# A change to a kernel

A Trainium2 kernel in raw Bass. Each change is traced through the code before it is run; then its result is given, and at the end why.

## The inputs

From the reference program:

~~~python
D_MODEL = 1024
BATCH = 1
SEQ = 256
DEPTH = 1
CONV_C = 1024
CONV_W = 31
FOX_HEADS = 16
FOX_HD = 64
FOX_W = FOX_HEADS * FOX_HD
Q_BLOCK = 128
IN_SPLITS = (CONV_C, CONV_C, FOX_W, FOX_W, FOX_W, FOX_HEADS, D_MODEL, D_MODEL)
IN_COLS = sum(IN_SPLITS)
PEER_HEADS = 8
PEER_NKEYS = 128
PEER_EXPERTS = PEER_NKEYS * PEER_NKEYS
PEER_DK = 256
PEER_TOPK = 16
PEER_CHUNK = 128
EPS = 1e-6
NEG = -1e30
MEM_LEN = 256
MIX_WIDTH = 768
N_BRANCHES = 3
RNN_BLOCKS = 8
RNN_BLOCK = MIX_WIDTH // RNN_BLOCKS
RNN_CONV = 4
LRU_C = 8.0
GLA_HEADS = 4
GLA_DK = MIX_WIDTH // 2 // GLA_HEADS
GLA_DV = MIX_WIDTH // GLA_HEADS
GLA_LOW_RANK = 16
GLA_NORMALIZER = 16.0
GLA_CHUNK = 64
MEM_HEADS = 4
MEM_HEAD_DIM = MIX_WIDTH // MEM_HEADS
D_FF = 3 * D_MODEL
FFN_CONV = 3
IN_SPLITS_2 = (MIX_WIDTH, GLA_HEADS * GLA_DK, GLA_HEADS * GLA_DK, GLA_HEADS * GLA_DV,
             GLA_HEADS * GLA_DV, GLA_LOW_RANK, MEM_HEADS * MEM_HEAD_DIM, N_BRANCHES * D_MODEL)
N_IN = sum(IN_SPLITS_2)
def setup_inputs(seed=0):
    out = dict(first_inputs(seed))
    for name, value in second_inputs(seed + 1).items():
        if name != "x":
            out[name + "_2"] = value
    return out
def setup_inputs(seed=0):
    import zlib
    import numpy as np
    out = dict(_drawn_inputs(seed))
    spreads = {}
    factors = {'norm_mix_2': 3.541,
     'rnn_conv_b_2': 23.264,
     'rg_b_a_2': 200.0,
     'rg_b_x_2': 64.0,
     'gla_b_decay_2': 21.751,
     'gla_norm_2': 8.0,
     'mem_norm_2': 8.0,
     'norm_ffn_2': 12.233,
     'ffn_conv_b_2': 24.776,
     'final_norm_2': 23.399}
    for name, (base, spread) in spreads.items():
        noise = np.random.default_rng([zlib.crc32(name.encode()), seed]).standard_normal(out[name].shape)
        drawn = base * np.exp(spread * noise) if base else spread * noise
        out[name] = __import__('jax').numpy.asarray(drawn.astype(out[name].dtype))
    for name, factor in factors.items():
        out[name] = (out[name] * factor).astype(out[name].dtype)
    return out
~~~

## The kernel

This version passes the check below. Parts that the changes do not touch are left out, as marked.

~~~python
from contextlib import ExitStack
import math
import numpy as np
import concourse.bass as bass
from concourse import mybir
F32 = mybir.dt.float32
F32R = mybir.dt.float32r
BF16 = mybir.dt.bfloat16
F16 = mybir.dt.float16
U32 = mybir.dt.uint32
ALU = mybir.AluOpType
ACT = mybir.ActivationFunctionType
AX = mybir.AxisListType
P = 128
T = 256
TT = T // P
D = 1024
KD = D // P
EPS = 1e-6
NEG = -1e30
TILE = 1024
# ... lines 22 to 28 left out
HEADS, HD = 16, 64
QB = T // P
PH, NK, DK, TOPK = 8, 128, 256, 16
# ... lines 32 to 41 left out
GH, GDK, GDV, LOW = 4, 96, 192, 16
GCHUNK = 64
NCH = T // GCHUNK
MH, MHD = 4, 192
# ... lines 46 to 71 left out
        self.index = index
        self.raw = raw
        self.bank = bank
        self.split = split
        self.landing = {}
        self.last = {}
        self.bank_use = 0
        self.tenant = 0
def plan_chunks():
    plan, order = {}, []
# ... lines 82 to 85 left out
        plan[name] = []
        for _ in range(count):
# ... lines 88 to 118 left out
    for name, count in (("zqk", 3), ("zv", 3), ("zmq", 3), ("gate0", 4), ("zg", 4), ("branch0", 4),
# ... lines 120 to 124 left out
def build(nc, t):
    plan, order = plan_chunks()
    ctx = ExitStack()
    with ctx:
# ... lines 129 to 132 left out
        gemm = [ctx.enter_context(nc.psum_tensor(f"gemm{i}", [P, 512], F32)) for i in range(BANKS)]
        aux = [ctx.enter_context(nc.psum_tensor(f"aux{i}", [P, 512], F32)) for i in range(4)]
        def pair(bank, rows=P):
            return bank[0:rows, :].rearrange("p (n t) -> p n t", n=2)
# ... lines 137 to 144 left out
        std = sb("std", [P, T])
        rstd = sb("rstd", [P, T])
        params = sb("params", [P, NPAR])
        ones = sb("ones", [P, P])
# ... lines 149 to 152 left out
        epsc = sb("epsc", [P, 1])
        root = sb("root", [P, 1])
# ... lines 155 to 170 left out
            def carve(*shape, rows=P, dt=F32):
                n = math.prod(shape) // (2 if dt in (BF16, F16) else 1)
                v = base[0:rows, at[0]:at[0] + n]
                at[0] += n
                assert at[0] <= base.shape[1], (at[0], shape)
                if dt != F32:
                    v = v.bitcast(dt)[:, 0:math.prod(shape)]
                names = "abcd"[:len(shape)]
                if len(shape) == 1:
                    return v
                return v.rearrange(f"p ({' '.join(names)}) -> p {' '.join(names)}",
                                   **dict(zip(names, shape)))
            return carve
        PROBS = 3
        CAUSAL = 3 * P
        carve = carver(big)
        PADC = CONV_W - 1
        sq = carve(KD, T)
        zc = carve(KD, PADC + T)
        zv = carve(KD, T)
        sig = carve(KD, T)
# ... lines 192 to 198 stand in the diff
        fc_part = carve(T, rows=HEADS, dt=BF16)
        mask = carve(CAUSAL)
        carve = carver(big, AFTER_X)
        p_sb = carve(PROBS, CAUSAL)
        pT_sb = carve(2, CAUSAL)
        q_odd = carve(KD, T)
        ob = carve(KD, T)
        x_sq = zv
        ga = carve(KD, T)
        gb = carve(KD, T)
        nmax, rsum, rrec = [carve(HEADS * QB) for _ in range(3)]
        act_peer = big[:, :].rearrange("p (i t) -> p i t", t=T)
        carve = carver(big, 64 * T)
# ... lines 212 to 225 left out
        carve = carver(small)
        e1T, e2T = [carve(T, dt=F16) for _ in range(2)]
# ... lines 228 to 236 left out
        carve = carver(big, KD * T)
# ... lines 238 to 256 left out
        lam = [carve(K96, rows=C96) for _ in range(7)]
        decay = carve(GH, NCH, rows=GDK)
        mnm, msum, mrec = [carve(MH * QB) for _ in range(3)]
# ... lines 260 to 262 left out
        carve = carver(big, AT_M)
# ... lines 264 to 266 left out
        carve = carver(big, AT_M + 5 * KD * T)
        out_c = carve(K96, T, rows=C96)
        carve = carver(big, AT_M + 2 * KD * T)
        spare = carve(2, KD, C96)
        carve = carver(big, 3 * KD * T)
        experts = carve(TT, D)
# ... lines 273 to 277 left out
        carve = carver(small)
# ... lines 279 to 284 left out
        carve = carver(big, KD * T)
        uc = carve(2, 2, T)
        ffg, ffp = [[aux[n + b][:, 0:T] for b in range(2)] for n in (0, 2)]
        carve = carver(big, AT_X)
# ... lines 289 to 340 left out
        def par(name, col=0, rows=P, n=1):
            c = PCOL[name] + col
            return params[0:rows, c:c + n]
        def by_k(tile, m, rows=P, n=KD):
# ... lines 345 to 347 left out
        def moved(eng, chunks):
            for b in sorted({c.bank for c in chunks}):
                eng.wait_ge(evacuated[b], max(c.bank_use for c in chunks if c.bank == b))
        def subtract(eng, c, it=None, tiles=(0, 1), n=TILE):
            for v in tiles:
# ... lines 353 to 359 left out
                if c.index in packed:
                    hi, lo = by_k(w_hi[v], P), by_k(w_lo[v], P)
                    eng.tensor_tensor(lo[:, :, 0:C96], by_k(raw[c.raw][v], C96), hi[:, :, 0:C96], ALU.subtract)
                    eng.tensor_tensor(lo[:, :, C96:P], spare_columns(packed[c.index][1] + v), hi[:, :, C96:P],
                                      ALU.subtract).then_inc(lo_ready[v], 1)
                    continue
                rows = tile_rows.get(c.index, P)
                eng.tensor_tensor(w_lo[v][0:rows, 0:n], raw[c.raw][v][0:rows, 0:n], w_hi[v][0:rows, 0:n],
                                  ALU.subtract).then_inc(lo_ready[v], 1)
        NARROW = {name: KD * C96 for name in ("zg",)}
        PACKED = ("mem_k", "z_rnn", "zqk", "zmq")
        SPILL = P - C96
# ... lines 372 to 387 left out
        def _(sp):
# ... lines 389 to 392 left out
            def load(c, v, src):
                last = c.last[v]
                if last is not None and last.split is not None:
                    sp.wait_ge(lo_ready[v], last.split + 1)
                elif last is not None:
                    sp.wait_ge(tile_done[v], last.index + 1)
                rows, n = src.shape
                sp.dma_start(raw[c.raw][v][0:rows, 0:n], src).then_inc(landed[c.raw][v], 16)
            def load_packed(name, c, v, n):
                s = PACKED.index(name)
                if n % 3 == 0:
                    if s:
                        last = plan[PACKED[s - 1]][(n + 2) // 2]
                        sp.wait_ge(lo_ready[n % 2], last.split + 1)
# ... lines 407 to 442 left out
        def _(pool):
            pool.memset(epsc[:, :], EPS).then_inc(consts, 1)
            pool.memset(ones[:, :], 1.0).then_inc(consts, 1)
# ... lines 446 to 454 left out
            pool.memset(fc_parts, 0.0).then_inc(consts, 1)
# ... lines 456 to 498 left out
        def _(pe):
            def product(c, m, it=None, x=(h_hi, h_lo), rows=P):
                for v in range(2):
                    product_tile(c, v, m, it, x, rows)
# ... lines 503 to 523 left out
            def paced_product(c, m, rounded, split, before, x=(h_hi, h_lo), step=2):
                bank_free(c)
                both = pair(gemm[c.bank], m)
# ... lines 527 to 553 left out
            def keep_warm(count):
                for _ in range(count):
# ... lines 556 to 567 left out
            def by_token(c, x=(h_hi, h_lo)):
                pe.wait_ge(evacuated[c.bank], c.bank_use - 1)
                def part(x, w, v, begins=False, ends=False):
                    for tt in range(TT):
                        for k in range(KD // 2):
                            mm = pe.matmul(pair(gemm[c.bank])[:, tt, :],
# ... lines 574 to 584 left out
            def sum_pair(i, n, src=sq, bank=aux[3]):
                pe.wait_ge(paired, 4 * i + n + 1)
                mm = pe.matmul(bank[:, 0:T], ones[:, :], src[:, 2 * n, :], start=(n == 0), stop=(n == 3),
# ... lines 588 to 590 left out
            def sum_squares(i, src=sq, bank=aux[3]):
# ... lines 592 to 596 left out
            keep_warm(NORM_WAIT)
            paced_product(order[0], P, h_rounded, h_split, 0)
            for c in order[1:plan["f"][0].index]:
                product(c, P)
            narrow(plan["f"][0], HEADS, sq)
            for c in plan["q"] + plan["k"]:
                product(c, P)
# ... lines 604 to 618 stand in the diff
                    pe.wait_ge(scores_moved, h - 1)
                q, bank = (q_odd if h % 2 else q_even), aux[h % 2]
                for qb, cols in enumerate((slice(0, P), slice(P, CAUSAL))):
                    pe.matmul(bank[:, cols], q[:, h // 2, qb * P:(qb + 1) * P], kT[:, h // 2, 0:(qb + 1) * P],
                              start=(qb == 0), stop=False, skip_group_check=True)
                for qb, cols in enumerate((slice(0, P), slice(P, CAUSAL))):
                    mm = pe.matmul(bank[:, cols], sel[:, h, :], fc_parts[:, 0:(qb + 1) * P],
# ... lines 626 to 634 left out
            def values(h):
                pe.wait_ge(pT_ready, h + 1)
                if h % 2 == 0 and h:
                    pe.wait_ge(ob_ready, h // 2)
                out = pair(aux[3])[:, h % 2, :]
                both = slice(h // 2 * P, (h // 2 + 1) * P)
                pe.matmul(out, vtok[:, 0, both], pT_sb[:, h % 2, 0:T], start=True, stop=False, skip_group_check=True)
                pe.matmul(out[:, P:T], vtok[:, 1, both], pT_sb[:, h % 2, T:CAUSAL], start=False, stop=True,
                          skip_group_check=True).then_inc(pv_done, 1)
            pe.wait_ge(consts, N_CONSTS)
# ... lines 645 to 651 stand in the diff
                if j + 1 < HEADS:
                    scores(j + 1)
                if j:
                    turn_probs(j - 1)
                    name, i, v = beside_heads[j - 1]
                    if name == "conv_out":
                        pe.wait_ge(y_split, 2)
                    product_tile(plan[name][i], v, P, x=(h_hi, h_lo) if name == "gb" else (y_hi, y_lo))
                    values(j - 1)
            paced_product(plan["fox_out"][0], P, ob_rounded, ob_split, 0, (x_hi, x_lo), step=1)
            for c in plan["fox_out"][1:]:
                product(c, P, x=(x_hi, x_lo))
            paced_product(plan["mix_out"][0], P, y_rounded, y_split, 2, (y_hi, y_lo))
            for i, c in enumerate(plan["mix_out"][1:]):
                product(c, P, x=(y_hi, y_lo))
# ... lines 667 to 670 left out
            for c in plan["peer_q"][1:]:
                product(c, P)
# ... lines 673 to 675 left out
            for g in range(TT * 4):
# ... lines 677 to 679 left out
                else:
                    moved(pe, plan["peer_q"][2 * g:2 * g + 2])
# ... lines 682 to 689 left out
            def expert_scores(first, last):
                with pe.Fori(first, last) as it:
                    for c in plan["u"][:BANKS]:
                        product(c, P, it)
# ... lines 694 to 710 left out
            with pe.Fori(0, ITS // 2) as it:
                for s in range(BANKS):
                    gate_planes(0, s, it)
                    product(plan["u"][HALF + s], P, it)
            moved(pe, plan["u"])
# ... lines 716 to 719 left out
            def expert_values(c, it):
                for v in range(2):
                    pe.wait_ge(hi_ready[v], it * BANKS + (c.split + 1))
                    steps = ((w_hi, a_hi, a_rounded), (w_hi, a_lo, a_split), (w_lo, a_hi, lo_ready[v]))
                    for w, a, ready in steps:
                        n = c.split + 1 if w is w_lo else c.index - plan["ev"][0].index + 1
                        pe.wait_ge(ready, it * BANKS + n)
                        for tt in range(TT):
                            for half in range(2):
                                mm = pe.matmul(gemm[2 * half + tt][:, :], a[:, c.raw, v, tt * P:(tt + 1) * P],
                                               w[v][:, half * (D // 2):(half + 1) * (D // 2)],
# ... lines 731 to 962 left out
        def _(act):
# ... lines 964 to 970 left out
            def deviation(i, bank=aux[3]):
# ... lines 972 to 974 left out
                act.activation(std[:, :], bank[:, 0:T], ACT.Sqrt, bias=epsc[:, :],
                               scale=1.0 / D).then_inc(stdev, 1)
            def round_h(j):
                for q in range(4):
                    part = slice(2 * q, 2 * q + 2)
                    act.wait_ge(h_ready, 4 * j + q + 1)
                    act.activation(h_hi[:, part, :], sq[:, part, :], ACT.Copy).then_inc(h_rounded, 1)
# ... lines 982 to 1003 left out
            def look_ahead(upto, tiles=2):
                end = min(2 * upto + tiles, 2 * len(order))
                for n in range(ahead[0], end):
                    c, v = order[n // 2], n % 2
                    if c.split is not None:
                        round_tile(c, v)
                ahead[0] = max(ahead[0], end)
            def evacuate(c, out, src, func=ACT.Copy, **kw):
                look_ahead(c.index + 1)
                taken(act, c)
                act.activation(out, src, func, **kw).then_inc(evacuated[c.bank], 1)
            def evacuate_packed(c, dst, spilled):
                n, bank = packed[c.index][1], pair(gemm[c.bank])
                look_ahead(c.index + 1)
                taken(act, c)
                act.activation(dst, bank[0:C96], ACT.Copy)
                for v in range(2):
                    block, j = divmod(n + v, 3)
                    ins = act.activation(spilled[j * SPILL:(j + 1) * SPILL, block], bank[C96:P, v, :], ACT.Copy)
                ins.then_inc(evacuated[c.bank], 1)
# ... lines 1024 to 1026 left out
            look_ahead(0)
            round_h(0)
            for j in range(4):
                gc, vc = plan[f"conv_in{j}"]
                evacuate(gc, sig[:, 2 * j:2 * j + 2, :], pair(gemm[gc.bank]), ACT.Sigmoid)
                evacuate(vc, zc[:, 2 * j:2 * j + 2, PADC:], pair(gemm[vc.bank]))
            fchunk = plan["f"][0]
            act.wait_ge(params_in, 16)
            evacuate(fchunk, fy, gemm[fchunk.bank][0:HEADS, 0:T], ACT.Identity, bias=par("fox_bf", rows=HEADS))
            for i, c in enumerate(plan["q"]):
                look_ahead(c.index + 1)
                taken(act, c)
                act.wait_ge(consts, N_CONSTS)
                act.activation(q_even[0:HD, 2 * i:2 * i + 2, :], pair(gemm[c.bank])[0:HD], ACT.Copy)
                act.activation(q_odd[HD:P, 2 * i:2 * i + 2, :], pair(gemm[c.bank])[HD:P],
                               ACT.Copy).then_inc(evacuated[c.bank], 1)
                if i < CPARTS:
                    rows = slice(i * APART, i * APART + HEADS)
                    act.activation(sel[rows], ident[rows, rows].unsqueeze(2).to_broadcast([HEADS, HEADS, P]),
                                   ACT.Copy).then_inc(sel_ready, 1)
            def conv_to_sbuf(j):
                act.wait_ge(conv_summed, j + 1)
# ... lines 1049 to 1092 stand in the diff
                    u = QB * h + qb
                    ins = act.activation(p_sb[:, h % PROBS, cols], p_sb[:, h % PROBS, cols], ACT.Exp,
                                         bias=nmax[:, u:u + 1], accum_out=rsum[:, u:u + 1])
                ins.then_inc(exp_done, 1)
            def copy_turned(h):
                act.wait_ge(pT_psum, h + 1)
                if h >= 2:
# ... lines 1100 to 1105 stand in the diff
                if pair_done is not None:
                    act.wait_ge(pv_done, 2 * pair_done + 2)
                    act.activation(ob[0:HD, pair_done, :], aux[3][0:HD, 0:T], ACT.Copy)
                    act.activation(ob[HD:P, pair_done, :], aux[3][HD:P, T:2 * T], ACT.Copy).then_inc(ob_ready, 1)
                if 1 <= j <= HEADS:
                    copy_turned(j - 1)
                if j + 1 < HEADS:
                    exponent(j + 1)
                if j in Y_STEPS:
                    part = slice(4 * Y_STEPS.index(j), 4 * Y_STEPS.index(j) + 4)
                    act.wait_ge(conv_act, 1)
                    act.activation(y_hi[:, part, :], zv[:, part, :], ACT.Copy).then_inc(y_rounded, 1)
                if j < HEADS:
                    name, i, v = beside_heads[j]
                    look_ahead(plan[name][i].index, v + 1)
                elif j == HEADS:
                    look_ahead(plan["fox_out"][0].index)
                if pair_done is not None:
                    if pair_done < 4:
                        gate_raw(4 + pair_done)
                    act.wait_ge(ob_ready, pair_done + 1)
                    act.activation(x_hi[:, pair_done, :], ob[:, pair_done, :], ACT.Copy).then_inc(ob_rounded, 1)
            act.activation(gb, gb, ACT.Sigmoid).then_inc(gates_on, 1)
            act.wait_ge(tile_done[1], plan["conv_out"][-1].index + 1)
            for i in range(4):
                part = slice(2 * i, 2 * i + 2)
                look_ahead(plan["fox_out"][i].index + 1)
                act.wait_ge(mix_ready, i + 1)
                act.activation(y_hi[:, part, :], ga[:, part, :], ACT.Copy).then_inc(y_rounded, 1)
            def added(name):
                def ready(n):
                    look_ahead(plan[name][n].index + 1)
                    moved(act, plan[name][n:n + 1])
# ... lines 1139 to 1142 left out
            for i, c in enumerate(plan["peer_q"]):
                evacuate(c, qp[:, 2 * i:2 * i + 2, :], pair(gemm[c.bank]))
            look_ahead(plan["u"][0].index)
# ... lines 1146 to 1150 left out
            def gelu(c, plane, it):
                taken(act, c, it)
                act.activation(act_peer[:, plane, :], pair(gemm[c.bank]),
                               ACT.Gelu_apprx_tanh).then_inc(evacuated[c.bank], 1)
            def gelus(first, last):
                with act.Fori(first, last) as it:
# ... lines 1157 to 1162 left out
            def value_steps(first, its):
                with act.Fori(0, its) as it:
                    for s in range(first, first + BANKS):
# ... lines 1166 to 1172 left out
            def last_value_steps(first):
                for s in range(first, min(first + BANKS, P // 2 - 1)):
# ... lines 1175 to 1180 left out
            act.activation(sc, sc, ACT.Exp).then_inc(gate_exp, 1)
# ... lines 1182 to 1224 left out
            act.activation(mv[:, :, 0:CW], pair(gemm[mem_v[0].bank]), ACT.Copy).then_inc(evacuated[mem_v[0].bank], 1)
# ... lines 1226 to 1231 left out
            act.activation(lam[1], lam[0], ACT.Exp).then_inc(lam_exp, 1)
            act.wait_ge(lam_exp, 1)
            act.activation(lam[2], lam[1], ACT.Ln, bias=1.0).then_inc(lam_ln, 1)
# ... lines 1235 to 1242 left out
            for h in range(GH):
                act.activation(gy[:, h, :], pair(aux[h // 2], GDK)[:, h % 2, :], ACT.Identity,
                               bias=par("gla_b_decay_2", h, GDK)).then_inc(gla_y, 1)
            look_ahead(plan["zv"][1].index, 1)
            act.wait_ge(gla_abs, 1)
            act.activation(eg, eg, ACT.Exp).then_inc(gla_soft, 1)
            look_ahead(plan["zv"][1].index)
            act.wait_ge(gla_soft, 1)
            act.activation(emg, eg, ACT.Ln, bias=1.0).then_inc(gla_soft, 1)
            for i, c in enumerate(plan["zv"]):
                evacuate(c, vg[:, :, i * CW:(i + 1) * CW], pair(gemm[c.bank]))
            for h in range(K96):
# ... lines 1255 to 1259 left out
                act.activation(rg[:, h, :], bank[:, 0, :], ACT.Sigmoid, bias=par("rg_b_a_2", h, C96)).then_inc(rg_moved, 1)
                act.activation(ig[:, h, :], bank[:, 1, :], ACT.Sigmoid, bias=par("rg_b_x_2", h, C96)).then_inc(rg_moved, 1)
            def mem_exp(u):
# ... lines 1263 to 1265 left out
                act.activation(mp[:, u % 2, :], aux[u % 2][:, 0:MEM], ACT.Exp, bias=mnm[:, u:u + 1],
                               scale=MHD ** -0.5, accum_out=msum[:, u:u + 1]).then_inc(ms_exp, 1)
# ... lines 1268 to 1274 left out
            def gla_decays():
                act.wait_ge(gla_sum, 2)
                last = gl.rearrange("p h (n i) -> p (h n) i", i=GCHUNK)[:, :, GCHUNK - 1]
                act.activation(eg, gl, ACT.Exp, scale=1.0 / 16).then_inc(gla_exp, 1)
                act.activation(emg, gl, ACT.Exp, scale=-1.0 / 16).then_inc(gla_exp, 1)
                act.activation(ekd, gy, ACT.Exp, scale=1.0 / 16).then_inc(gla_exp, 1)
                act.activation(decay.rearrange("p h n -> p (h n)"), last, ACT.Exp, scale=1.0 / 16).then_inc(gla_exp, 1)
            def rnn_decay():
                act.wait_ge(la_ready, 1)
                act.activation(ra, rg, ACT.Exp).then_inc(a_ready, 1)
            def rnn_tanh():
                act.wait_ge(a_ready, 1)
                act.activation(rg, rg, ACT.Tanh, scale=-1.0).then_inc(tanh_ready, 1)
            def rnn_root():
                act.wait_ge(w_ready, 1)
                act.activation(rg, rg, ACT.Sqrt).then_inc(root_ready, 1)
            beside = {0: gla_decays, 1: rnn_decay, 2: rnn_tanh}
            for u in range(MH * QB + 2):
                if u < MH * QB:
                    mem_exp(u)
                if u >= 3 and u % 2:
# ... lines 1296 to 1298 left out
                    act.activation(out_c[:, 2 * h:2 * h + 2, :], pair(aux[3], C96), ACT.Copy).then_inc(mo_moved, 1)
# ... lines 1300 to 1319 left out
            for i, c in enumerate(plan["zg"]):
                look_ahead(c.index + 1)
                taken(act, c)
                act.activation(sg[:, 2 * i:2 * i + 2, :], pair(gemm[c.bank], C96), ACT.Sigmoid).then_inc(sg_sig, 1)
# ... lines 1324 to 1326 left out
                if i == 2:
                    moved(act, plan["gate0"])
                    act.activation(gate, gate, ACT.Sigmoid).then_inc(gate0_on, 1)
# ... lines 1330 to 1341 left out
            for h0 in range(0, GH, 2):
                for h in (h0, h0 + 1):
                    for parity in range(2):
# ... lines 1345 to 1347 left out
                        act.activation(by_parity(sq, h, parity), bank, ACT.Square).then_inc(o_squared, 1)
                look_ahead(plan["branch0"][h0].index + 1)
                for h in (h0, h0 + 1):
                    act.wait_ge(o_sumsq, h + 1)
                    act.activation(eg[:, h, :], aux[2 * (h % 2)][0:C96, 0:T], ACT.Sqrt, bias=epsc[0:C96, :],
                                   scale=1.0 / GDV).then_inc(o_std, 1)
# ... lines 1354 to 1375 left out
            def ffn_last_tap(c, b, n, it=0):
# ... lines 1377 to 1379 left out
                for v in range(2):
                    act.activation(uc[:, b, v, :], pair(gemm[c.bank])[:, v, :], ACT.Identity,
                                   scale=ffn_column("ffn_conv_w_2", v, n, 3, 2),
                                   bias=ffn_column("ffn_conv_b_2", v, n)).then_inc(ffn_first, 1)
# ... lines 1384 to 1416 left out
        def _(dve):
            count = [0]
            def step(ins):
                count[0] += 1
                ins.then_inc(dve_step, 1)
            def settle(behind=0):
                if count[0] > behind:
                    dve.wait_ge(dve_step, count[0] - behind)
            def pair_squares(i, n, src=sq):
                dve.wait_ge(squared, 4 * i + n + 1)
                dve.tensor_tensor(src[:, 2 * n, :], src[:, 2 * n, :], src[:, 2 * n + 1, :], ALU.add).then_inc(paired, 1)
            def normalise(i, src, dst, gain, step_tiles=KD, beside=None, inverse=rstd[:, :]):
# ... lines 1429 to 1431 left out
                dve.reciprocal(inverse, std[:, :]).then_inc(rstd_done, 1)
                dve.wait_ge(rstd_done, i + 1)
                for k in range(KD):
                    ins = dve.scalar_tensor_tensor(dst[:, k, :], src[:, k, :], par(gain, k), inverse,
                                                   ALU.mult, ALU.mult)
                    if k % step_tiles == step_tiles - 1:
                        ins.then_inc(normed, 1)
                    if beside and k in (1, 3, 5):
                        beside(k // 2 + 1)
            def normalise_split(i, j, gain, inverse=rstd[:, :]):
                dve.wait_ge(stdev, i + 1)
                dve.reciprocal(inverse, std[:, :]).then_inc(rstd_done, 1)
                dve.wait_ge(rstd_done, i + 1)
                def rest(q):
# ... lines 1446 to 1449 left out
                    dve.tensor_tensor(h_lo[:, part, :], sq[:, part, :], h_hi[:, part, :],
                                      ALU.subtract).then_inc(h_split, 1)
                for k in range(KD):
                    ins = dve.scalar_tensor_tensor(sq[:, k, :], xres[:, k, :], par(gain, k), inverse,
                                                   ALU.mult, ALU.mult)
                    if k % 2:
                        ins.then_inc(h_ready, 1)
# ... lines 1457 to 1460 left out
            def rest_parts(dst, src, part_hi, rounded, split, parts=2):
                n = KD // parts
                for i in range(parts):
                    part = slice(n * i, n * i + n)
                    dve.wait_ge(rounded, i + 1)
                    dve.tensor_tensor(dst[:, part, :], src[:, part, :], part_hi[:, part, :],
                                      ALU.subtract).then_inc(split, 1)
            def add_to_residual(name, norm, src=sq):
                for i, c in enumerate(plan[name]):
                    taken(dve, c)
                    part = xres[:, 2 * i:2 * i + 2, :]
                    dve.tensor_tensor(part, part, pair(gemm[c.bank]), ALU.add).then_inc(evacuated[c.bank], 1)
# ... lines 1473 to 1478 left out
            for j in range(4):
                moved(dve, plan[f"conv_in{j}"])
# ... lines 1481 to 1483 left out
                for w in range(CONV_W):
                    for k in (2 * j, 2 * j + 1):
                        tap = par("conv_w", k * CONV_W + w)
                        acc = pair(aux[j])[:, k % 2, :]
                        if w == 0:
                            step(dve.tensor_scalar(acc, zc[:, k, 0:T], tap, par("conv_b", k), ALU.mult, ALU.add))
                            continue
                        settle(1)
                        ins = dve.scalar_tensor_tensor(acc, zc[:, k, w:w + T], tap, acc, ALU.mult, ALU.add)
                        if w == CONV_W - 1 and k % 2:
# ... lines 1494 to 1531 stand in the diff
                    dve.wait_ge(pT_psum, h - PROBS + 1)
                dve.scalar_tensor_tensor(p_sb[:, h % PROBS, :], aux[h % 2][:, 0:CAUSAL], HD ** -0.5, mask,
                                         ALU.mult, ALU.add).then_inc(scores_moved, 1)
                dve.wait_ge(scores_moved, h + 1)
                for qb, cols in enumerate((slice(0, P), slice(P, CAUSAL))):
                    u = QB * h + qb
                    ins = dve.tensor_reduce(nmax[:, u:u + 1], p_sb[:, h % PROBS, cols], AX.X, ALU.max, negate=True)
                ins.then_inc(negmax_ready, 1)
            def divide(h):
                dve.wait_ge(exp_done, h + 1)
                step(dve.reciprocal(rrec[:, QB * h:QB * h + QB], rsum[:, QB * h:QB * h + QB]))
                settle()
                for qb, cols in enumerate((slice(0, P), slice(P, CAUSAL))):
                    u = QB * h + qb
# ... lines 1546 to 1563 stand in the diff
                    dve.wait_ge(y_rounded, half + 1)
                    dve.tensor_tensor(y_lo[:, part, :], zv[:, part, :], y_hi[:, part, :],
                                      ALU.subtract).then_inc(y_split, 1)
                if j >= 4 and j % 2 == 0:
                    i = (j - 4) // 2
                    dve.wait_ge(ob_rounded, i + 1)
                    dve.tensor_tensor(x_lo[:, i, :], ob[:, i, :], x_hi[:, i, :], ALU.subtract).then_inc(ob_split, 1)
                if j >= 11 and j % 2:
# ... lines 1572 to 1574 left out
                    dve.wait_ge(gates_on, 1)
                    moved(dve, plan["ga"][2:])
                    part = ga[:, 2 * i:2 * i + 2, :]
                    dve.tensor_tensor(part, part, pair(gemm[c.bank]), ALU.mult).then_inc(evacuated[c.bank], 1)
            dve.wait_ge(gates_on, 2)
            def mix_rest(i):
                part = slice(2 * i, 2 * i + 2)
                dve.wait_ge(y_rounded, 2 + i + 1)
                dve.tensor_tensor(y_lo[:, part, :], ga[:, part, :], y_hi[:, part, :], ALU.subtract).then_inc(y_split, 1)
            for i, c in enumerate(plan["fox_out"]):
                taken(dve, c)
                a, b = ga[:, 2 * i:2 * i + 2, :], gb[:, 2 * i:2 * i + 2, :]
                dve.tensor_tensor(b, b, pair(gemm[c.bank]), ALU.mult).then_inc(evacuated[c.bank], 1)
                moved(dve, [c, plan["conv_out"][i]])
                dve.tensor_tensor(a, a, b, ALU.add).then_inc(mix_ready, 1)
# ... lines 1590 to 1593 left out
            moved(dve, plan["mix_out"])
# ... lines 1595 to 1615 left out
            for tt in range(TT):
# ... lines 1617 to 1622 left out
                step(dve.tensor_tensor(cand.rearrange("p h (a b) -> p h a b", a=TOPK),
                                       heads_first.unsqueeze(3).to_broadcast([P, PH, TOPK, TOPK]),
                                       topv[:, :, 1].unsqueeze(2).to_broadcast([P, PH, TOPK, TOPK]), ALU.add))
# ... lines 1626 to 1647 left out
            for tt in range(TT):
                ins = dve.tensor_tensor(sc[:, tt], sc[:, tt], grec[:, tt].unsqueeze(2).to_broadcast([P, PH, TOPK]),
                                        ALU.subtract)
            ins.then_inc(topk_done, 1)
# ... lines 1652 to 1675 left out
            def hots(half, s, it):
# ... lines 1677 to 1687 left out
                for part in range(GATE_PARTS):
                    ins = dve.tensor_tensor(hot1[:, b, part], hot, along(gate_parts[:, part, tokens], P // 2), ALU.mult)
                ins.then_inc(hots_ready[b], 1)
# ... lines 1691 to 1697 left out
            def subtract_acts(c, plane, it):
                dve.wait_ge(a_rounded, it * BANKS + (c.index - plan["ev"][0].index + 1))
                dve.tensor_tensor(a_lo[:, c.raw, :, :], act_peer[:, plane, :], a_hi[:, c.raw, :, :],
                                  ALU.subtract).then_inc(a_split, 1)
# ... lines 1702 to 1734 left out
            for b in range(BANKS):
                dve.wait_ge(experts_turned, b + 1)
                part = xres[:, 2 * b:2 * b + 2, :]
                dve.tensor_tensor(part, part, pair(aux[b]), ALU.add).then_inc(x2_done, 1)
            def pair_psum(i, n):
                dve.wait_ge(squared, 4 * i + n + 1)
                dve.tensor_tensor(sq[:, 2 * n, :], sq[:, 2 * n, :], aux[n][:, 0:T], ALU.add).then_inc(paired, 1)
# ... lines 1742 to 1767 left out
            for h0 in range(0, K96, 2):
                moved(dve, plan["z_rnn"][h0 // 2:h0 // 2 + 1] or plan["z_rnn"])
                for w in range(RNN_CONV):
                    for h in (h0, h0 + 1):
# ... lines 1772 to 1777 left out
                        ins = dve.scalar_tensor_tensor(xr[:, h, :], zr[:, h, w:w + T], tap, xr[:, h, :],
# ... lines 1779 to 1781 left out
                        else:
                            ins.then_inc(rnn_conv, 1)
# ... lines 1784 to 1788 left out
            for h in range(GH):
                ins = dve.tensor_tensor_scan(gl[:, h, :], keep[0:GDK, :], gy[:, h, :], 0.0, ALU.mult, ALU.add)
            ins.then_inc(gla_sum, 1)
            dve.wait_ge(gla_sum, 1)
            glc = gl.rearrange("p h (n i) -> p (h n) i", i=GCHUNK)
            dve.tensor_tensor(gy.rearrange("p h (n i) -> p (h n) i", i=GCHUNK),
                              glc[:, :, GCHUNK - 1:GCHUNK].to_broadcast([GDK, GH * NCH, GCHUNK]), glc,
                              ALU.subtract).then_inc(gla_sum, 1)
# ... lines 1797 to 1822 left out
            def one_minus():
                dve.wait_ge(tanh_ready, 1)
                dve.scalar_tensor_tensor(rg, rt, 1.0, rg, ALU.add, ALU.mult).then_inc(w_ready, 1)
            def recur():
# ... lines 1827 to 1830 left out
                for h in range(K96):
                    ins = dve.tensor_tensor_scan(out_a[:, h, :], ra[:, h, :], ig[:, h, :], 0.0, ALU.mult, ALU.add)
                ins.then_inc(rnn_done, 1)
# ... lines 1834 to 1842 left out
            def silu(i):
# ... lines 1844 to 1846 left out
                dve.tensor_tensor(part, part, pair(gemm[bank], C96), ALU.mult).then_inc(evacuated[bank], 1)
            def gla_states(n):
                for half in range(2):
# ... lines 1850 to 1855 left out
                    for i in range(2):
                        h = 2 * half + i
                        dve.wait_ge(states_done, 2 if n == 1 else 2 + h + 1)
                        dve.scalar_tensor_tensor(states[:, h, n, :], states[:, h, n - 1, :], decay[:, h, n:n + 1],
                                                 bank[0:GDK, i * GDV:(i + 1) * GDV],
                                                 ALU.mult, ALU.add).then_inc(states_done, 1)
# ... lines 1862 to 1870 left out
            def merge(b, i):
# ... lines 1872 to 1875 left out
                if b == 0:
                    dve.tensor_tensor(m, g, pair(gemm[c.bank]), ALU.mult).then_inc(evacuated[c.bank], 1)
                    return
                dve.tensor_tensor(g, g, pair(gemm[c.bank]), ALU.mult).then_inc(evacuated[c.bank], 1)
# ... lines 1880 to 1882 left out
                dve.tensor_tensor(m, m, g, ALU.add).then_inc(merge_done, 1)
            def merged_rest(i):
                part = slice(2 * i, 2 * i + 2)
                dve.wait_ge(m_rounded, i + 1)
                dve.tensor_tensor(m_lo[:, part, :], merged[:, part, :], x_hi[:, part, :], ALU.subtract).then_inc(m_split, 1)
# ... lines 1888 to 1914 left out
            def ffn_convolve(s, n, it=0):
                b, c = s % 2, plan["up"][s]
                dve.wait_ge(ffn_first, n * 2 + 2)
                for w in (1, 0):
                    for v in range(2):
# ... lines 1920 to 1924 left out
                        ins = dve.scalar_tensor_tensor(uc[:, b, v, back:], pair(gemm[c.bank])[:, v, 0:T - back], tap,
                                                       uc[:, b, v, back:], ALU.mult, ALU.add)
                        if w:
                            ins.then_inc(dve_step, 1)
                        elif v == 0:
                            ins.then_inc(ffn_conv, 1)
                        else:
                            ins.then_inc(evacuated[c.bank], 1)
# ... lines 1933 to 1939 left out
            def ffn_subtract(b, n):
                dve.wait_ge(ffn_rounded, n + 1)
                plane = slice(n, n + 1) if isinstance(n, int) else bass.ds(n, 1)
                dve.tensor_tensor(f_lo[:, plane, :].rearrange("p a t -> p (a t)"), ffp[b],
                                  f_hi[:, plane, :].rearrange("p a t -> p (a t)"),
                                  ALU.subtract).then_inc(ffn_split, 1)
# ... lines 1946 to 1959 left out
            for pr in range(4):
# ... lines 1961 to 1963 left out
                dve.tensor_tensor(part, part, pair(aux[pr]), ALU.add).then_inc(x4_done, 1)
# ... lines 1965 to 1967 left out
def _per_partition(v, rows=P):
# ... lines 1969 to 1972 left out
def _columns(w, m, rows=P):
# ... lines 1974 to 1986 left out
    for name, first in (("q", Q0), ("k", K0), ("ga", GA0), ("gb", GB0)):
# ... lines 1988 to 1998 left out
    for name, first, n in (("z_rnn", Z_RNN, MW), ("zq", Z_Q, GH * GDK), ("zk", Z_K, GH * GDK), ("zmq", Z_MQ, MW),
                           ("zg", Z_G, MW)):
# ... lines 2001 to 2035 left out
~~~

## The check

Each version is built for the chip and then run in the instruction-level simulator with its race detector on. The run must end, and the outputs must be finite and agree with the reference within bounds. A version can fail by a data race, a semaphore race, a deadlock, NaN or inf, wrong values, a read of memory that it has not written, or a refusal by the build. The simulator fills memory that was never written with NaN and refuses most reads of bytes that still belong to an earlier tile.

## Change 1, to the kernel above

~~~diff
--- before.py
+++ after.py
@@ -192,7 +192,7 @@
         q_even = carve(KD, T)
         kT = carve(KD, T)
         vtok = carve(TT, D)
-        fy, fa, fe, fl, fc, fc8 = [carve(T, rows=HEADS) for _ in range(6)]
+        fy, fa, fe, fl, fc = [carve(T, rows=HEADS) for _ in range(5)]
         CPARTS, APART = 3, 32
         fc_parts = carve(T, rows=CPARTS * APART, dt=BF16)
         sel = carve(HEADS, P, rows=CPARTS * APART, dt=BF16)
@@ -604,15 +604,11 @@
             for c in plan["v"]:
                 by_token(c)
             product(plan["ga"][0], P)
+            product(plan["ga"][1], P)
             pe.wait_ge(conv_done, 1)
             for k in range(KD // 2):
                 mm = pe.matmul(aux[2][:, 0:T], ones[:, :], sq[:, k, :], start=(k == 0), stop=(k == KD // 2 - 1))
             mm.then_inc(mean_ready, 1)
-            product(plan["ga"][1], P)
-            pe.wait_ge(ln_paired, 1)
-            for k in range(KD // 2):
-                mm = pe.matmul(aux[3][:, 0:T], ones[:, :], sq[:, k, :], start=(k == 0), stop=(k == KD // 2 - 1))
-            mm.then_inc(ln_sumsq, 1)
             product(plan["ga"][2], P)
             def scores(h):
                 if h >= 2:
@@ -645,7 +641,12 @@
             moved(pe, plan["q"] + plan["k"] + plan["v"])
             pe.wait_ge(c_ready, 1)
             pe.wait_ge(sel_ready, CPARTS)
+            pe.wait_ge(conv_moved, 4)
             scores(0)
+            pe.wait_ge(ln_paired, 1)
+            for k in range(KD // 2):
+                mm = pe.matmul(aux[3][:, 0:T], ones[:, :], sq[:, k, :], start=(k == 0), stop=(k == KD // 2 - 1))
+            mm.then_inc(ln_sumsq, 1)
             product(plan["ga"][3], P)
             pe.wait_ge(ln_std, 1)
             for j in range(HEADS + 1):
@@ -1049,44 +1050,43 @@
                 act.activation(zv[:, 2 * j:2 * j + 2, :], pair(aux[j]), ACT.Copy).then_inc(conv_moved, 1)
             for i, c in enumerate(plan["k"]):
                 evacuate(c, kT[:, 2 * i:2 * i + 2, :], pair(gemm[c.bank]))
+                if i == 0:
+                    moved(act, plan["f"])
+                    act.activation(fa, fy, ACT.Abs).then_inc(f_abs, 1)
+                    act.wait_ge(f_abs, 1)
+                    act.activation(fe, fa, ACT.Exp, scale=-1.0).then_inc(f_exp, 1)
+                if i == 1:
+                    act.wait_ge(f_exp, 1)
+                    act.activation(fl, fe, ACT.Ln, bias=1.0).then_inc(f_soft, 1)
             conv_to_sbuf(0)
             for i, c in enumerate(plan["v"]):
                 evacuate(c, vtok[:, :, i * CW:(i + 1) * CW], pair(gemm[c.bank]))
-                if i % 2:
-                    conv_to_sbuf(1 + i // 2)
-            look_ahead(plan["ga"][1].index)
-            conv_to_sbuf(3)
-            act.wait_ge(f_abs, 1)
-            act.activation(fe, fa, ACT.Exp).then_inc(f_exp, 1)
-            act.wait_ge(f_exp, 1)
-            act.activation(fl, fe, ACT.Ln, bias=1.0).then_inc(f_soft, 1)
+                if i == 1:
+                    conv_to_sbuf(1)
+                if i == 2:
+                    conv_to_sbuf(2)
+                    look_ahead(plan["ga"][0].index, 1)
+                    conv_to_sbuf(3)
             def gate_raw(i, func=ACT.Copy):
                 c = (plan["ga"] + plan["gb"])[i]
                 dst = ga if i < 4 else gb
                 evacuate(c, dst[:, 2 * (i % 4):2 * (i % 4) + 2, :], pair(gemm[c.bank]), func)
             gate_raw(0)
-            act.wait_ge(centered, 1)
+            gate_raw(1)
             for half in range(2):
                 part = slice(4 * half, 4 * half + 4)
+                act.wait_ge(centered, half + 1)
                 act.activation(sq[:, part, :], zv[:, part, :], ACT.Square).then_inc(ln_squared, 1)
-            gate_raw(1)
+            act.activation(root[:, :], epsc[:, :], ACT.Sqrt)
+            gate_raw(2)
             act.wait_ge(ln_sumsq, 1)
             act.wait_ge(rstd_done, 1)
             act.activation(std[:, :], aux[3][:, 0:T], ACT.Sqrt, bias=epsc[:, :], scale=1.0 / D).then_inc(ln_std, 1)
-            moved(act, plan["ga"][:2])
-            act.activation(ga[:, 0:4, :], ga[:, 0:4, :], ACT.Sigmoid).then_inc(gates_on, 1)
             def norm_gate(first, last):
                 for k in range(first, last):
                     act.wait_ge(ln_scaled, k + 1)
                     act.activation(sq[:, k, :], zv[:, k, :], ACT.Sigmoid,
                                    bias=par("conv_ln_b", k)).then_inc(ln_sig, 1)
-            look_ahead(plan["ga"][2].index + 1)
-            norm_gate(0, 3)
-            gate_raw(2, ACT.Sigmoid)
-            look_ahead(plan["ga"][3].index + 1, 1)
-            norm_gate(3, 6)
-            look_ahead(plan["ga"][3].index + 1)
-            norm_gate(6, KD)
             def exponent(h):
                 act.wait_ge(negmax_ready, h + 1)
                 for qb, cols in enumerate((slice(0, P), slice(P, CAUSAL))):
@@ -1100,6 +1100,12 @@
                     act.wait_ge(pv_done, h - 1)
                 act.activation(pT_sb[:, h % 2, :], aux[2][:, 0:CAUSAL], ACT.Copy).then_inc(pT_ready, 1)
             exponent(0)
+            look_ahead(plan["gb"][0].index, 1)
+            moved(act, plan["ga"][:3])
+            act.activation(ga[:, 0:6, :], ga[:, 0:6, :], ACT.Sigmoid).then_inc(gates_on, 1)
+            norm_gate(0, 4)
+            look_ahead(plan["gb"][0].index)
+            norm_gate(4, KD)
             gate_raw(3, ACT.Sigmoid)
             for j in range(HEADS + 3):
                 pair_done = (j - 3) // 2 if j >= 3 and j % 2 else None
@@ -1494,38 +1500,35 @@
                             ins.then_inc(conv_summed, 1)
                         else:
                             step(ins)
+            dve.wait_ge(conv_summed, 4)
+            dve.wait_ge(conv_moved, 3)
+            dve.tensor_tensor(sq[:, 0:2, :], zv[:, 0:2, :], pair(aux[1]), ALU.add)
+            dve.tensor_tensor(sq[:, 2:4, :], zv[:, 4:6, :], pair(aux[3]), ALU.add).then_inc(conv_done, 1)
+            fc8 = aux[0][0:HEADS, 0:T]
             moved(dve, plan["f"])
-            dve.wait_ge(conv_moved, 4)
-            dve.tensor_tensor(sq[:, 0:4, :], zv[:, 0:4, :], zv[:, 4:8, :], ALU.add).then_inc(conv_done, 1)
-            dve.scalar_tensor_tensor(fa, fy, -1.0, fy, ALU.mult, ALU.min).then_inc(f_abs, 1)
-            dve.wait_ge(mean_ready, 1)
-            for k in range(KD):
-                ins = dve.scalar_tensor_tensor(zv[:, k, :], aux[2][:, 0:T], -1.0 / D, zv[:, k, :], ALU.mult, ALU.add)
-            ins.then_inc(centered, 1)
             dve.wait_ge(f_soft, 1)
             step(dve.scalar_tensor_tensor(fa, fy, 0.0, fl, ALU.min, ALU.subtract))
             settle()
             step(dve.tensor_tensor_scan(fc, keep[0:HEADS, 1:2].to_broadcast([HEADS, T]), fa, 0.0, ALU.mult, ALU.add))
             settle()
-            dve.wait_ge(ln_squared, 2)
-            dve.tensor_tensor(sq[:, 0:4, :], sq[:, 0:4, :], sq[:, 4:8, :], ALU.add).then_inc(ln_paired, 1)
             step(dve.tensor_scalar(fc8, fc, -math.sqrt(HD), None, ALU.mult))
             settle()
             for n in range(CPARTS):
-                step(dve.tensor_copy(fc_parts[0:HEADS] if n == 0 else fc_part, fc8))
-                settle()
-                if n:
-                    ins = dve.tensor_copy(fc_parts[n * APART:n * APART + HEADS], fc_part)
+                ins = dve.tensor_copy(fc_parts[n * APART:n * APART + HEADS], fc8)
                 if n < CPARTS - 1:
-                    step(dve.tensor_tensor(fc8, fc8, fc_parts[0:HEADS] if n == 0 else fc_part, ALU.subtract))
+                    step(dve.tensor_copy(fc_part, fc8))
+                    settle()
+                    step(dve.tensor_tensor(fc8, fc8, fc_part, ALU.subtract))
                     settle()
             ins.then_inc(c_ready, 1)
-            dve.wait_ge(ln_std, 1)
-            step(dve.reciprocal(rstd[:, :], std[:, :]))
-            settle()
+            dve.wait_ge(mean_ready, 1)
+            dve.wait_ge(conv_moved, 4)
             for k in range(KD):
-                dve.scalar_tensor_tensor(zv[:, k, :], zv[:, k, :], par("conv_ln_g", k), rstd[:, :],
-                                         ALU.mult, ALU.mult).then_inc(ln_scaled, 1)
+                ins = dve.scalar_tensor_tensor(zv[:, k, :], aux[2][:, 0:T], -1.0 / D, zv[:, k, :], ALU.mult, ALU.add)
+                if k % 4 == 3:
+                    ins.then_inc(centered, 1)
+            dve.wait_ge(ln_squared, 2)
+            dve.tensor_tensor(sq[:, 0:4, :], sq[:, 0:4, :], sq[:, 4:8, :], ALU.add).then_inc(ln_paired, 1)
             def move_scores(h):
                 dve.wait_ge(scores_ready, h + 1)
                 if h >= PROBS:
@@ -1546,18 +1549,28 @@
                     ins = dve.tensor_scalar(p_sb[:, h % PROBS, cols], p_sb[:, h % PROBS, cols], rrec[:, u:u + 1], None,
                                             ALU.mult)
                 ins.then_inc(probs_ready, 1)
+            def norm_silu(first, last):
+                for k in range(first, last):
+                    dve.wait_ge(ln_sig, k + 1)
+                    ins = dve.scalar_tensor_tensor(zv[:, k, :], zv[:, k, :], par("conv_ln_b", k), sq[:, k, :],
+                                                   ALU.add, ALU.mult)
+                    if k == KD - 1:
+                        ins.then_inc(conv_act, 1)
             move_scores(0)
+            dve.wait_ge(ln_std, 1)
+            step(dve.reciprocal(rstd[:, :], std[:, :]))
+            settle()
             for k in range(KD):
-                dve.wait_ge(ln_sig, k + 1)
-                ins = dve.scalar_tensor_tensor(zv[:, k, :], zv[:, k, :], par("conv_ln_b", k), sq[:, k, :],
-                                               ALU.add, ALU.mult)
-            ins.then_inc(conv_act, 1)
+                dve.scalar_tensor_tensor(zv[:, k, :], zv[:, k, :], par("conv_ln_g", k), rstd[:, :],
+                                         ALU.mult, ALU.mult).then_inc(ln_scaled, 1)
             divide(0)
             for j in range(HEADS + 3):
                 if j + 1 < HEADS:
                     move_scores(j + 1)
                 if 1 <= j < HEADS:
                     divide(j)
+                if j < 2:
+                    norm_silu(j * KD // 2, (j + 1) * KD // 2)
                 if j in Y_STEPS:
                     half = Y_STEPS.index(j)
                     part = slice(4 * half, 4 * half + 4)
~~~

### Trace

1. The hunks, in order.
   - Carve: `fc8` leaves the SBUF list, so five tiles remain.
   - PE: `ga[1]` moves before the mean. The square-sum into `aux[3]` moves after `scores(0)`, which gains `conv_moved` 4.
   - ACT: Abs, Exp and Ln of the forget gate move into the k loop. `conv_to_sbuf` 2 and 3 move earlier, `centered` is waited in halves, `root` is written, and the gate sigmoid and `norm_gate` move after `exponent(0)`.
   - DVE: the mean's partial sums read `aux[1]` and `aux[3]`, `fc8` becomes `aux[0][0:HEADS, 0:T]`, and the gate parts, centering, scaling and `norm_silu` are reordered.

2. `fc8` in PSUM: whose bytes are in `aux[0]`? Conv pair 0 was, read by `conv_to_sbuf(0)`, which makes `conv_moved` 1. DVE has passed `dve.wait_ge(conv_moved, 3)`. The next PE writer, `scores(0)`, waits `c_ready`, incremented by the last copy that reads `fc8`. Each instruction has at most one PSUM tensor input: in `tensor_tensor(fc8, fc8, fc_part)` the second is in SBUF. The output is fp32, which the Trainium skill's PSUM page permits VectorE to write. Shape [16, 256] fits a bank, and the first write is the scaling by -8.

3. The part loop.
   - n=0: copy to rows 0:16, copy to `fc_part`, settle, subtract, settle.
   - n=1: the same with rows 32:48.
   - n=2: copy to rows 64:80, then `c_ready`.
   
   Does the unstepped copy lose a race with the subtraction? It reads `fc8`, and a later instruction on the same engine overwrites it only after a settle on a still later copy. The Trainium skill calls the VectorE queue strict FIFO, and the settle covers the intervening instruction. The read-after-write pairs all have a settle. The pool's clear of `fc_parts` is ordered through `f_soft`, since ACT waited `consts` in its q loop before producing it.

4. Forget-gate arithmetic: `fa` is now |fy|, `fe = exp(-fa)`, and `fl = ln(1+fe)`. The old code had -|fy| with exp of it, so the values match. The Abs, Exp, Ln chain waits `moved(act, plan["f"])`, `f_abs` and `f_exp`. DVE overwrites `fa` only after `f_soft` 1, so ACT's read of it is over. The `f_abs` producer is now ACT alone, with one increment and one wait.

5. The mean. `zv[:, 0:2]` is conv pair 0 and `aux[1]` pair 1; `zv[:, 4:6]` is pair 2 and `aux[3]` pair 3. The four planes of `sq` thus sum all eight k tiles. Moves run in order 0, 1, 2, 3, so `conv_moved` 3 makes both zv slices present. `conv_summed` 4 settles the DVE accumulations. Does `sq` still have a reader in `narrow(plan["f"][0], HEADS, sq)`? DVE's `moved(dve, plan["f"])` now comes after the write, but `conv_moved` 3 follows ACT's evacuation of f in ACT order, so that product is complete.

6. Bank sharing at that point. ACT's `conv_to_sbuf(3)` waits `conv_summed` 4 and reads `aux[3]`; DVE waits `conv_summed` 4 and `conv_moved` 3 and also reads `aux[3]`. `conv_moved` 4 is not waited before DVE's read, so nothing orders the two. Both are reads, so no byte depends on their order. The Trainium skill's PSUM page, however, says two engines reading one bank and quadrant at once collide. DVE reads `aux[1]` (512 elements) first while ACT may go straight to `aux[3]`, which staggers them but does not order them. Whether the check counts two reads as a bank conflict is not shown; this stays the open risk. `aux[1]` itself was moved at 2, so its read is exclusive.

7. PE writers after that. The mean writes `aux[2]` after `conv_done`, behind `conv_moved` 3, so ACT's read of bank 2 is over. The square-sum writes `aux[3]` after `conv_moved` 4 and `ln_paired`, which follows DVE's read. `values` writes `aux[3]` only after `ln_std`, whose instruction is the reader of the sum. `turn_probs` into `aux[2]` comes after that same wait, past centering.

8. Centering: in-place zv writes wait `mean_ready` and `conv_moved` 4; increments fall at k=3 and k=7. ACT's squares wait 1 and 2 for the matching halves, and overwrite `sq` only after the mean matmuls have read it. DVE adds halves after `ln_squared` 2. `norm_gate` overwrites `sq` after `ln_scaled`, which lies behind `ln_std` and `ln_sumsq`.

9. Cycle search. PE finishes ga0 and ga1 and then waits `conv_done`, needing only ACT's first three moves. ACT's `look_ahead(plan["ga"][0].index, 1)` needs PE past v3 tile 0, whose tiles `evacuate` of v2 has rounded. `gate_raw(1)` rounds ga2, needing PE past ga1, which precedes the wait. DVE reaches `mean_ready` with `f_soft` already given. PE's ga2 feeds `gate_raw(2)`; PE then does `scores(0)`, waits `ln_paired`, and gives `ln_sumsq`. ACT gives `ln_std`; DVE has done `move_scores(0)` by then, so `exponent(0)` is released. DVE scales, `divide(0)` gets `exp_done` 1, and ACT proceeds to gb0 rounding once PE has done ga3, placed before PE's `ln_std` wait.

10. Head loop. At j=0 DVE does tiles 0 to 3 and at j=1 tiles 4 to 7, then `conv_act`. `ln_sig` reaches 8 before ACT's loop. In the middle, at j=1, `move_scores(2)` needs PE's `scores(2)`, and `divide(1)` needs `exponent(1)`, issued at ACT j=0 ahead of any `Y_STEPS` wait. ACT waiting `conv_act` therefore does not block it. DVE waiting `y_rounded` at j=0 would block, since `conv_act` comes at j=1; the values of `Y_STEPS` are left out, and at 1 or above `conv_act` comes first. The last trips change nothing.

11. Gates: planes 0 to 5 are raw from ga0 to ga2, sigmoided together after `moved(act, plan["ga"][:3])`; planes 6 and 7 get Sigmoid in `gate_raw(3, ACT.Sigmoid)`. The DVE product waits `gates_on` 1 and `moved(dve, plan["ga"][2:])`, covering both. `root` is written from `epsc`, after ACT's consts wait; no printed line reads `root`.

12. Weighing: dataflow and waits close throughout. The riskiest new access is `fc8` in `aux[0]`, closed by `conv_moved` 3 before and `c_ready` after. The unordered pair of reads on `aux[3]` remains the likeliest way to fail, as a bank conflict; the hidden `Y_STEPS` comes second. The forecast is a pass, with moderate confidence.

Verdict before the run: it passes the check (chance of passing: 64 in 100).

### Result

The version failed with a data race.

~~~text
PsumBankConflict: PSUM bank conflict (core 0): DVE READ(aux3) and the earlier Activation READ(aux3) both use PSUM bank 7, partitions 0-31, and nothing orders them: the earlier instruction is Activation instruction #85 and engine DVE is only synchronized with Activation instructions through #83.
Prior Instruction I-10298 : ACT Activation wait:S[conv_summed]>=4 out=[dt.float32@big_set+5872:[[32768, 128], [1, 512]]] in=[dt.float32@aux3_set:[[512, 128], [1, 512]], 0, 1, 0] func=ActivationFunctionType.Copy  update:S[conv_moved]++1
Current Instruction I-13252 : DVE TensorTensor out=[dt.float32@big_set+512:[[32768, 128], [1, 512]]] in=[dt.float32@big_set+5360:[[32768, 128], [1, 512]], dt.float32@aux3_set:[[512, 128], [1, 512]]] op=AluOpType.add  update:S[conv_done]++1
Prior Instruction Traceback:
  File 
~~~

## Trying a fix

Step 6 already found this. Activation instruction #85 is `conv_to_sbuf(3)`, which reads `aux[3]` and makes `conv_moved` 4. DVE's second partial sum reads that bank knowing only `conv_moved` 3, hence "through #83". The repair must put `conv_moved` 4 before this add; `aux[1]` is already covered.

~~~diff
--- before.py
+++ after.py
@@ -1504,4 +1504,5 @@
             dve.wait_ge(conv_moved, 3)
             dve.tensor_tensor(sq[:, 0:2, :], zv[:, 0:2, :], pair(aux[1]), ALU.add)
+            dve.wait_ge(conv_moved, 4)
             dve.tensor_tensor(sq[:, 2:4, :], zv[:, 4:6, :], pair(aux[3]), ALU.add).then_inc(conv_done, 1)
             fc8 = aux[0][0:HEADS, 0:T]
~~~

The added wait orders the two readers of `aux[3]`. It adds no printed cycle: ACT reaches `conv_to_sbuf(3)` after v2 and one rounding, which needs PE only as far as v3, ahead of PE's `conv_done` wait. The other printed uses of `aux[0]`, `aux[1]` and `aux[2]` look ordered. The hidden `Y_STEPS` and whatever else the first fault masked remain the risk, so a pass is likely but not certain. Chance of passing: 82 in 100.

The patched version passed the check.

The pass confirms that `conv_moved` 4 before the second add removes the reported conflict and that no cycle results under the check; the patched version was not run on a chip. The patch cures the fault and gives up the overlap of ACT's copy with that add and with the DVE work behind it. That the rounding "needs PE only as far as v3" rests partly on `round_tile`, which is left out. The later wait for `conv_moved` 4 is now redundant.

## Why change 1 failed

The rule is in the Trainium skill's PSUM page: two engines on one bank and quadrant at once collide, reads against reads included. The kernel before the change read only `zv` for the mean, after `dve.wait_ge(conv_moved, 4)`, so DVE had no PSUM read there.

A run on a chip could go wrong: that page reports error status 1004 and mostly wrong data for colliding readers, VectorE against ScalarE included, if the reads overlap in time. Not run on a chip.

The trace in hindsight. Step 6 reached the exact pair and wrote "nothing orders the two", then left it as an open risk with "Both are reads, so no byte depends on their order" and "Whether the check counts two reads as a bank conflict is not shown". The list under "The check" names a data race and no bank conflict, and only the result puts a PSUM bank conflict under data race. The PSUM page that the step cited, however, counts reads against reads and says that colliding readers mostly get wrong data. Step 12 kept this as the likeliest failure yet forecast a pass. Its "dataflow and waits close throughout" was false for this pair, and the riskiest new access was this read of `aux[3]`, not `fc8`.

Step 7's "which follows DVE's read" is true for `aux[3]` but does not help the two readers. Step 9's "DVE has done `move_scores(0)` by then" is not guaranteed: nothing orders that work before ACT's `ln_std`. For the search it is enough that `move_scores(0)` comes before DVE's wait for `ln_std`, which holds. Step 12's second risk, `Y_STEPS`, is untouched by the repair, and the patched version passed with it, so it was no fault under the check.

To carry over. When a change lets a second engine read a PSUM bank directly, check that a wait orders it with every other engine's access to that bank and quadrant, reads included, and count which increment belongs to the copy of that bank.
